# A change to a kernel

A Trainium2 kernel in raw Bass. Each change is traced through the code before it is run; then its result is given, and at the end why.

## The inputs

From the reference program:

~~~python
D_MODEL = 1024
BATCH = 1
SEQ = 2048
DEPTH = 1
HEAD_DIM = 64
A_HEADS = 8
B_HEADS = 8
B_KV_HEADS = 2
IDX_HEADS = 4
IDX_DIM = 64
TOPK_MAX = 256
WINDOW = 128
BLOCK = 128
N_BUCKETS = 32
MAX_DISTANCE = 128
D_FF = 3072
CONV_W = 3
LN_EPS = 1e-5
ALPHA = (2 * DEPTH) ** 0.25
BETA = (8 * DEPTH) ** -0.25
A_Q = A_HEADS * HEAD_DIM
A_KV = HEAD_DIM
IDX_Q = IDX_HEADS * IDX_DIM
IDX_K = IDX_DIM
IDX_W = IDX_HEADS
B_Q = B_HEADS * HEAD_DIM
B_KV = B_KV_HEADS * HEAD_DIM
GATE = 2 * D_MODEL
IN_SIZES = (A_Q, A_KV, A_KV, IDX_Q, IDX_K, IDX_W, B_Q, B_KV, B_KV, GATE)
IN_VALUE_SLOTS = (2, 8)
D_IN = sum(IN_SIZES)
SPLIT_POINTS = tuple(int(c) for c in np.cumsum(IN_SIZES)[:-1])
kernel_name = "hybrid_dsa_swa_sink_gated_deepnorm"
_drawn_inputs = setup_inputs
def setup_inputs(seed: int = 0) -> dict:
    key = jax.random.key(seed)
    ks = jax.random.split(key, 16)
    f32 = jnp.float32
    nrm = lambda k, shape, s: jax.random.normal(k, shape, f32) * s
    col_scale = jnp.concatenate([
        jnp.full((n,), BETA if idx in IN_VALUE_SLOTS else 1.0, f32)
        for idx, n in enumerate(IN_SIZES)])
    return {
        "x": nrm(ks[0], (BATCH, SEQ, D_MODEL), 1.0),
        "w_in": nrm(ks[1], (DEPTH, D_MODEL, D_IN), D_MODEL ** -0.5) * col_scale,
        "w_pa": nrm(ks[2], (DEPTH, A_Q, D_MODEL), A_Q ** -0.5 * BETA),
        "w_pb": nrm(ks[3], (DEPTH, B_Q, D_MODEL), B_Q ** -0.5 * BETA),
        "w_o": nrm(ks[4], (DEPTH, D_MODEL, D_MODEL), D_MODEL ** -0.5 * BETA),
        "attn_sinks": nrm(ks[5], (DEPTH, B_HEADS), 0.5),
        "rel_bias": nrm(ks[6], (N_BUCKETS, A_HEADS + B_HEADS), 0.5),
        "ln1_g": 1.0 + nrm(ks[7], (DEPTH, D_MODEL), 0.02),
        "ln1_b": nrm(ks[8], (DEPTH, D_MODEL), 0.02),
        "w_up": nrm(ks[9], (DEPTH, D_MODEL, 2 * D_FF), D_MODEL ** -0.5 * BETA),
        "conv_w": nrm(ks[10], (DEPTH, CONV_W, 2 * D_FF), CONV_W ** -0.5),
        "conv_b": nrm(ks[11], (DEPTH, 2 * D_FF), 0.02),
        "w_down": nrm(ks[12], (DEPTH, D_FF, D_MODEL), D_FF ** -0.5 * BETA),
        "ln2_g": 1.0 + nrm(ks[13], (DEPTH, D_MODEL), 0.02),
        "ln2_b": nrm(ks[14], (DEPTH, D_MODEL), 0.02),
    }
def setup_inputs(seed=0):
    import zlib
    import numpy as np
    out = dict(_drawn_inputs(seed))
    spreads = {}
    factors = {'w_pa': 4.281,
     'w_pb': 3.557,
     'w_o': 2.741,
     'attn_sinks': 29.528,
     'rel_bias': 7.048,
     'ln1_g': 7.754,
     'ln1_b': 8.184,
     'conv_b': 8.0,
     'ln2_g': 7.512,
     'ln2_b': 7.876}
    for name, (base, spread) in spreads.items():
        noise = np.random.default_rng([zlib.crc32(name.encode()), seed]).standard_normal(out[name].shape)
        drawn = base * np.exp(spread * noise) if base else spread * noise
        out[name] = __import__('jax').numpy.asarray(drawn.astype(out[name].dtype))
    for name, factor in factors.items():
        out[name] = (out[name] * factor).astype(out[name].dtype)
    return out
~~~

## The kernel

This version passes the check below. Parts that the changes do not touch are left out, as marked.

~~~python
from contextlib import ExitStack
import concourse.bass as bass
from concourse import mybir
ALU = mybir.AluOpType
ACT = mybir.ActivationFunctionType
AX = mybir.AxisListType
F32 = mybir.dt.float32
F32R = mybir.dt.float32r
BF16 = mybir.dt.bfloat16
I32 = mybir.dt.int32
P = 128
SEQ, DM, DH = 2048, 1024, 64
NB = SEQ // P
KT = DM // P
HEADS = 8
QW = HEADS * P
# ... lines 17 to 23 left out
C_QA, C_KA, C_QI, C_KI, C_WI, C_QB, C_KB, C_VB, C_G = 0, 512, 640, 896, 960, 964, 1476, 1604, 1732
D_IN = C_G + 2 * DM
NEG = -1.0e30
LOW = -3.0e38
CH = 512
NCH = SEQ // CH
# ... lines 30 to 41 left out
    def sb(self, name, shape, dt):
        return self.ctx.enter_context(self.nc.sbuf_tensor(f"{self.name}_{name}", shape, dt))
    def ps(self, name, shape, dt=F32):
# ... lines 45 to 56 left out
def stage_front(nc, xt, w_idx, w_main, rel, onehot, zt, mask, bands, ident, sca, khh, near, nearq, kva):
    with Stage(nc, "frt") as s:
# ... lines 59 to 79 left out
        wi = s.sb("wi", [P, NB, IDX_HEADS], F32)
# ... lines 81 to 89 left out
        row = first("row", [16, 2, BAND], F32)
# ... lines 91 to 106 left out
        S = {n: s.sem(n) for n in names}
# ... lines 108 to 111 left out
        work = [(n, c, min(CH, (n + 1) * P - c * CH)) for n in range(FIRST, NB) for c in range(-(-(n + 1) * P // CH))]
        upto = [sum(1 for n, c, w in work if n < 4 * (k + 1)) for k in range(NCH)]
# ... lines 114 to 186 left out
        def _(sp):
# ... lines 188 to 200 left out
            def store(j):
# ... lines 202 to 204 left out
                sp.dma_start(zt[r0:r0 + P, c0:c0 + CH], out[:, j % RO, :]).then_inc(S[f"st{j % RO}"], 16)
            def fetch():
# ... lines 207 to 210 left out
                sp.dma_start(kva[:], zt[C_KA:C_KA + P, :]).then_inc(S["pre"], 16)
                sp.wait_ge(S["sta"], 16 * HALF)
                sp.wait_ge(S["bst"], 32)
                for kind in range(2):
                    src = bass.AP(tensor=bands.tensor, offset=(16 + 8 * kind) * P * BAND + P - 1,
                                  ap=[[BAND - 1, P], [P * BAND, HEADS], [1, 2 * P]])
                    sp.dma_start(nearq[:, kind], src).then_inc(S["pre"], 16)
                    for step in range(2):
                        src = bass.AP(tensor=bands.tensor, offset=(8 * kind) * P * BAND + P - 1 + P * step,
                                      ap=[[BAND - 1, P], [P * BAND, HEADS], [1, P]])
                        sp.dma_start(near[:, kind, step, :].rearrange("p (h q) -> p h q", h=HEADS), src).then_inc(S["pre"], 16)
# ... lines 222 to 237 left out
            for m in range(2):
                sp.dma_start(bands[m], row[:, m, :].rearrange("h (o d) -> h o d", o=1)
                             .broadcast_to([16, P, BAND])).then_inc(S["bst"], 16)
# ... lines 241 to 335 left out
        def _(dve):
            n_dv = 0
            def link(ins):
                nonlocal n_dv
                n_dv += 1
                ins.then_inc(S["dv"], 1)
                return n_dv
# ... lines 343 to 372 left out
            def begin():
                dve.wait_ge(S["dg"], M)
                dve.wait_ge(S["limd"], NA + 1 + TURNS)
                for i in range(M):
# ... lines 377 to 379 left out
                    link(dve.tensor_scalar((gt, eq)[i % 2][:, 0:w], scores(i), 0.0, 0.0, ALU.is_ge, ALU.add, accum_out=cnt[:, i:i + 1]))
                dve.wait_ge(S["dv"], n_dv)
                dve.wait_ge(S["dv"], link(dve.tensor_scalar(neg[:], cnt[:], TOPK - 0.5, None, ALU.is_lt)))
                link(dve.tensor_scalar(step[:], neg[:], -2.0, 1.0, ALU.mult, ALU.add))
                dve.wait_ge(S["dv"], link(dve.tensor_scalar(neg1[:], neg[:], 1.0, None, ALU.mult)))
                link(dve.tensor_scalar(thr[:], neg1[:], 31, None, ALU.logical_shift_left))
                link(dve.tensor_copy(side[:, 0:ND], step[:, 0:ND]))
                link(dve.tensor_scalar(side[:, ND:M], step[:, ND:M], -1.0, None, ALU.mult))
                dve.wait_ge(S["dv"], n_dv)
                assert n_dv == dv_base
            def turn(t):
                v = link(dve.tensor_tensor(cand[:], thr[:], bits[:, t:t + 1].broadcast_to([P, M]), ALU.bitwise_or))
                assert v == dv_cand + PER * t
                dve.wait_ge(S["dv"], v)
                for i in range(ND):
# ... lines 395 to 397 left out
                    link(dve.tensor_scalar((gt, eq)[i % 2][:, 0:w], scores(i), cand[:, i:i + 1].bitcast(F32), 0.0,
# ... lines 399 to 401 left out
                dve.wait_ge(S["dv"], link(dve.tensor_tensor(dif[:], cnt[:], lim[:], ALU.subtract)))
                dve.wait_ge(S["dv"], link(dve.tensor_tensor(dif[:], dif[:], side[:], ALU.mult)))
                dve.wait_ge(S["dv"], link(dve.tensor_scalar(okm[:], dif[:], 0.0, -1.0, ALU.is_lt, ALU.add)))
                dve.wait_ge(S["dv"], link(dve.scalar_tensor_tensor(thr[:], okm[:], bits[:, t:t + 1], thr[:], ALU.bitwise_and, ALU.bitwise_or)))
            def adjust():
                assert n_dv == dv_turns
                dve.wait_ge(S["adj"], 1)
                for i in range(ND, M):
# ... lines 410 to 412 left out
                    link(dve.tensor_scalar((gt, eq)[i % 2][:, 0:w], scores(i), thr[:, i:i + 1].bitcast(F32), 0.0,
                                           ALU.is_gt, ALU.add, accum_out=cnt[:, i:i + 1]))
                dve.wait_ge(S["dv"], n_dv)
                v = link(dve.scalar_tensor_tensor(up1[:, ND:M], cnt[:, ND:M], TOPK - 0.5, step[:, ND:M], ALU.is_ge, ALU.mult))
                assert v == dv_above
                dve.wait_ge(S["adj"], 2)
            def keep(i):
                w = (blocks[i] + 1) * P
                src, t = scores(i), thr[:, i:i + 1].bitcast(F32)
                link(dve.tensor_scalar(eq[:, 0:w], src, t, None, ALU.is_equal))
                dve.wait_ge(S["dv"], link(dve.tensor_scalar(gt[:, 0:w], src, t, 0.0, ALU.is_gt, ALU.add, accum_out=cnt[:, i:i + 1])))
                link(dve.tensor_scalar(need[:, i:i + 1], cnt[:, i:i + 1], -1.0, float(TOPK), ALU.mult, ALU.add))
                dve.wait_ge(S["dv"], link(dve.tensor_tensor_scan(rank[:, 0:w], eq[:, 0:w], eq[:, 0:w], 0.0, ALU.add, ALU.max)))
                dve.wait_ge(S["dv"], link(dve.scalar_tensor_tensor(sel[:, 0:w], rank[:, 0:w], need[:, i:i + 1], eq[:, 0:w], ALU.is_le, ALU.mult)))
                dve.wait_ge(S["dv"], link(dve.tensor_tensor(sel[:, 0:w], sel[:, 0:w], gt[:, 0:w], ALU.add)))
# ... lines 428 to 450 left out
                    accumulate(j)
                    if j == len(work) - 1:
                        begin()
                elif op == "turn":
                    turn(j)
                elif op == "adjust":
                    adjust()
                elif op == "keep":
                    keep(j)
        @block.tensor
        def _(pe):
            def column(c, t, k):
                f0, w = t * P, min(P, WI - t * P)
                if t == 0 and k % 4 == 0:
                    pe.wait_ge(S["xld"], 2 * c + k // 4 + 1)
                    pe.wait_ge(S["iwl"], k // 4 + 1)
                if k == 0 and c:
                    pe.wait_ge(S["iq"], 3 * (c - 1) + t + 1)
                ins = split3(pe, acc[0:w, t, :], ih[:, k, f0:f0 + w], il[:, k, f0:f0 + w], xh[:, c % 2, k, :], xl[:, c % 2, k, :],
                             k == 0, k == KT - 1)
                if k == KT - 1:
                    ins.then_inc(S["cm"], 1)
            def score(g):
                n, c, w = work[g]
                q, n0 = n // 4, n % 4 * P
                pe.wait_ge(S["iq"], 3 * (q + 1))
                if g == 0:
                    pe.wait_ge(S["tev"], 1)
                for h in range(IDX_HEADS):
                    if g:
                        pe.wait_ge(S["rd"], IDX_HEADS * (g - 1) + h + 1)
                    pe.matmul(dots[:, h, 0:w], qst[:, q % 2, h, n0:n0 + P], khh[:, c * CH:c * CH + w], start=True, stop=False)
                    pe.matmul(dots[:, h, 0:w], qst[:, q % 2, h, n0:n0 + P], klo[:, c * CH:c * CH + w],
                              start=False, stop=True).then_inc(S["dm"], 1)
            def main(j, k):
                l, a = items[j]
                r = l % RW
                if k == 0:
                    pe.wait_ge(S["wld"], l + 1)
                    if x_load[j] < 4:
                        pe.wait_ge(S["xld"], 2 * (x_load[j] + 1))
                    else:
                        pe.wait_ge(S["xlp"], 2 * (x_load[j] - 3))
                    if j < 3:
                        pe.wait_ge(S["iq"], 3 * (NCH - 1) + j + 1)
                    elif j == 3:
                        pe.wait_ge(S["wiv"], NCH)
                    else:
                        pe.wait_ge(S["ev"], j - 3)
                ins = split3(pe, acc[:, j % 4, :], wh[:, r, k, :], wl[:, r, k, :], xh[:, a % 2, k, :], xl[:, a % 2, k, :],
                             k == 0, k == KT - 1)
                if k == KT - 1:
                    ins.then_inc(S["mm"], 1)
            for op, j, k in plan:
                if op == "col":
                    column(j, k // KT, k % KT)
                elif op == "tab":
                    pe.wait_ge(S["tl"], 48)
                    for m in range(2):
                        ins = pe.matmul(dots[0:16, m, 0:BAND], val[0:65, :], oh[0:65, m, :], start=True, stop=True)
                    ins.then_inc(S["tab"], 1)
                elif op == "wt":
                    pe.wait_ge(S["iev"], 3 * (j + 1))
                    if j:
                        pe.wait_ge(S["wiv"], j)
                    for n in range(4):
                        ins = pe.transpose(acc[:, 3, n * IDX_HEADS:(n + 1) * IDX_HEADS], wt[:, n * P:(n + 1) * P],
                                           ident[0:IDX_HEADS, 0:IDX_HEADS])
                    ins.then_inc(S["tr"], 1)
                elif op == "score":
                    score(j)
                elif op == "main":
                    main(j, k)
# ... lines 524 to 530 stand in the diff
        index = {b: i for i, b in enumerate(seq)}
        pairs = [2 if kind else n + 1 for kind, n in seq]
        first = [sum(pairs[:b]) for b in range(len(seq) + 1)]
        steps = [(b, i) for b in range(len(seq)) for i in range(pairs[b])]
        kr = s.sb("raw", [P, 2, QW], F32)
        qst = s.sb("qst", [P, NQ, QW], F32R)
        q2 = s.sb("q2", [P, NQ, QW], F32R)
        khh = s.sb("khh", [P, SEQ], F32R)
        klo = s.sb("klo", [P, SEQ], F32R)
        vhi = s.sb("vhi", [P, NB, P], F32R)
        vlo = s.sb("vlo", [P, NB, P], F32R)
        kbr = s.sb("kbr", [P, 2, 2, 2, P], F32)
        vbr = s.sb("vbr", [P, 2, 2, P], F32)
        khb, klb, vhb, vlb = (s.sb(n, [P, 6, 2, P], F32R) for n in ("khb", "klb", "vhb", "vlb"))
        bhi = s.sb("bhi", [P, 2, 2, QW], F32R)
        blo = s.sb("blo", [P, 2, 2, QW], F32R)
        bq = s.sb("bq", [P, 2, HEADS, 2 * P], BF16)
        msk = s.sb("msk", [P, 3, SEQ], BF16)
        cm = s.sb("cm", [P, 2 * P], BF16)
        cms = s.sb("cms", [P, P], BF16)
        idb = s.sb("idb", [P, P], BF16)
        idr = s.sb("idr", [P, P], F32R)
        nid = s.sb("nid", [P, P], F32)
        irep = s.sb("irep", [P, CH], BF16)
        ones = s.sb("ones", [P, P], F32R)
        junk = s.sb("junk", [P, 2, CH], BF16)
        mx = s.sb("mx", [P, HEADS, NCH], F32)
        mm8 = s.sb("mm8", [P, HEADS], F32)
        snk = s.sb("snk", [P, HEADS], F32)
        sq = s.ps("sq", [P, 2, CH])
        stp = s.ps("stp", [P, 2, QW])
        ov = s.ps("ov", [P, QW])
        banks = stp[:].rearrange("p a b -> p (a b)")
        names = ("lsn", "rnd", "kr", "kdone", "tp", "tpe", "vdone", "bhd", "bld", "c0", "c1", "c2", "cst",
                 "lq0", "lq1", "lm0", "lm1", "lm2", "lb0", "lb1", "qr", "qd", "kh", "kd", "vt", "vh", "vd", "sqd", "sqr", "dvl",
                 "dgd", "nm", "q2d", "std", "ex", "ph", "pl", "pv", "eva", "evd", "rc", "yd", "st0", "st1")
        S = {n: s.sem(n) for n in names}
        block = s.block()
        def tops_of(b):
            kind, n = seq[b]
            if kind:
                return [(h, 0) for h in range(0, HEADS, 2)]
            return [(h, c) for h in range(HEADS) for c in range(-(-(n + 1) * P // CH))]
        plan, later, pend = [], [], []
        for b, (kind, n) in enumerate(seq):
            pend.append([("q", b, 0)] + ([("kv", b, 0), ("vt", b, 0)] if kind else [])
                        + [("top", b, x) for x in tops_of(b)] + [("max", b, 0), ("spread", b, 0), ("spread", b, 1)])
        tick, nl, nv = 0, 0, 0
        asked, peaked, spread_at = {}, {}, {}
        def is_ready(op, b):
            n = seq[b][1]
            if op == "q":
                return b == len(asked) and (not asked or tick > asked[b - 1])
            if op == "kv":
                return n < 2 or nv >= first[index[1, n - 2] + 1]
            if op == "max":
                return b == 0 or b - 1 in spread_at and not pend[b - 1]
            if op == "spread":
                return tick >= peaked[b] + 2
            return tick >= asked[b] + 2
        while nv < len(steps):
            room, left = [], 2.2
            cur = steps[nl][0] if nl < len(steps) else len(seq)
            for b in range(min(len(seq), cur + NQ)):
                while pend[b] and left > 0.3 and is_ready(pend[b][0][0], b):
                    op, _, x = pend[b].pop(0)
                    if op == "q" or op == "kv":
                        asked[b] = tick
                        plan.append((op, b, x))
                        continue
                    room.append((op, b, x))
                    if op == "max":
                        peaked[b] = tick
                    elif op == "spread":
                        spread_at[b] = tick
                        left -= 0.5
                    elif op == "vt":
                        left = 0.0
                    else:
                        left -= 0.2 + (0.5 if seq[b][0] else min(CH, (seq[b][1] + 1) * P - x[1] * CH) / 1024.0)
            can = nl < len(steps) and not pend[steps[nl][0]] and spread_at[steps[nl][0]] + 1 < tick
            if can:
                plan.append(("logits", *steps[nl]))
                nl += 1
            plan += room[:1]
            if nv < (nl - LAG if can else nl):
                b, i = steps[nv]
                plan.append(("values", b, (i, 0)))
                plan += room[1:2]
                plan.append(("values", b, (i, 1)))
                plan += room[2:]
                nv += 1
                if i == pairs[b] - 1:
                    plan.append(("finish", b, 0))
                    later += [("invert", b, a) for a in range(4)] + [("scale", b, 0)]
            else:
                plan += room[1:]
            plan += later[:2]
            later = later[2:]
            tick += 1
        plan += later
        users, where = [], {}
        for op, b, x in plan:
            if op in ("top", "spread", "vt"):
                where[(op, b, x)] = len(users)
                users.append((op, b, x))
        tops = [u for u in users if u[0] == "top"]
        top_no = {u: i for i, u in enumerate(tops)}
        top_end = [1 + max(top_no[("top", b, x)] for x in tops_of(b)) for b in range(len(seq))]
        q_order = [b for op, b, x in plan if op == "q"]
        assert q_order == list(range(len(seq)))
        @block.sync
        def _(sp):
            def load_queries(b):
                kind, n = seq[b]
                c0 = C_QB if kind else C_QA
                if b >= 2:
                    sp.wait_ge(S["qd"], b - 1)
                for half in range(2):
                    sp.dma_start(kr[half * DH:(half + 1) * DH, b % 2, :].rearrange("p (h q) -> p h q", h=HEADS),
                                 zt[c0:c0 + HEADS * DH, n * P:(n + 1) * P].rearrange("(h d) q -> d h q", d=DH)
                                 ).then_inc(S[f"lq{b % 2}"], 16)
                if not kind and n >= 2:
                    i = masked.index(n)
# ... lines 655 to 677 stand in the diff
                    sp.dma_start(yt[kind, :, n * P:(n + 1) * P].rearrange("(a p) q -> p a q", p=P), y[:, b % 2]).then_inc(S[f"st{b % 2}"], 16)
            sp.wait_ge(S["st0"], 16 * NB)
            sp.wait_ge(S["st1"], 16 * NB)
        @block.gpsimd
        def _(pool):
            pool.memset(kbr[:], 0.0).then_inc(S["c1"], 1)
            pool.memset(vbr[:], 0.0).then_inc(S["c1"], 1)
            pool.memset(f32(klo[:]), 0.0).then_inc(S["c0"], 1)
            pool.memset(f32(klb[:]), 0.0).then_inc(S["c0"], 1)
            pool.memset(f32(khb[:]), 0.0).then_inc(S["c0"], 1)
            pool.memset(f32(vhi[:, :, DH:P]), 1.0).then_inc(S["c2"], 1)
            pool.memset(f32(vlo[:, :, DH:P]), 0.0).then_inc(S["c2"], 1)
            pool.memset(f32(vhb[:, :, :, DH:P]), 1.0).then_inc(S["c2"], 1)
            pool.memset(f32(vhb[:, 5, :, 0:DH]), 0.0).then_inc(S["c2"], 1)
            pool.memset(f32(vlb[:, :, :, DH:P]), 0.0).then_inc(S["c2"], 1)
            pool.memset(f32(vlb[:, 5, :, 0:DH]), 0.0).then_inc(S["c2"], 1)
            pool.memset(f32(ones[:]), 1.0).then_inc(S["c2"], 1)
            pool.memset(cms[:], NEG).then_inc(S["c2"], 1)
            pool.memset(cm[:], 0.0).then_inc(S["c0"], 1)
            pool.wait_ge(S["c0"], 4)
            pool.affine_select(out=cm[:], in_=cm[:], pattern=[[-1, 2 * P]], compare_op=ALU.is_ge, fill=NEG,
                               base=P, channel_multiplier=1).then_inc(S["c2"], 1)
            pool.wait_ge(S["c2"], 9)
            pool.memset(cms[:, 0:1], 0.0).then_inc(S["c2"], 1)
            pool.wait_ge(S["c2"], 10)
            pool.memset(f32(klo[DH:DH + 1]), 1.0).then_inc(S["c2"], 1)
            pool.wait_ge(S["c2"], 11)
            pool.memset(f32(klb[DH:DH + 1]), 1.0).then_inc(S["c2"], 1)
            pool.wait_ge(S["c2"], 12)
            for op, b, x in plan:
                if op == "logits":
                    k = first[b] + x
                    pool.wait_ge(S["ph"], k + 1)
                    pool.tensor_tensor(plo[:, k % PS, :], pf[:, k % PS, :], f32(phi[:, k % PS, :]), ALU.subtract).then_inc(S["pl"], 1)
                elif op == "scale":
                    pool.wait_ge(S["eva"], b + 1)
                    pool.wait_ge(S["evd"], b + 1)
                    pool.wait_ge(S["rc"], 4 * (b + 1))
                    pool.tensor_tensor(y[:, b % 2], y[:, b % 2], den[:, b % 2], ALU.mult).then_inc(S["yd"], 1)
        @block.scalar
        def _(act):
            def round_near(kind):
                if kind:
                    act.wait_ge(S["rnd"], 3)
                act.activation(bhi[:, kind], near[:, kind], ACT.Copy).then_inc(S["bhd"], 1)
            for half in range(2):
                act.activation(khh[half * DH:(half + 1) * DH], kva[0:DH], ACT.Copy).then_inc(S["kr"], 1)
            def queries(b):
                act.wait_ge(S[f"lq{b % 2}"], 32 * (b // 2 + 1))
                if b >= NQ:
                    act.wait_ge(S["std"], first[b - NQ + 1])
                act.activation(qst[:, b % NQ, :], kr[:, b % 2, :], ACT.Copy, scale=SCALE).then_inc(S["qr"], 1)
                act.activation(q2[0:DH, b % NQ, :], kr[0:DH, b % 2, :], ACT.Copy, scale=SCALE).then_inc(S["qr"], 1)
            def window_keys(n):
                act.wait_ge(S[f"lb{n % 2}"], 96 * (n // 2 + 1))
                act.wait_ge(S["c0"], 3)
                if n >= 2:
                    act.wait_ge(S["std"], first[index[1, n - 2] + 1])
                act.activation(khb[:, n % 2], kbr[:, n % 2, 0], ACT.Copy)
                act.activation(khb[:, 2 + n % 3], kbr[:, n % 2, 1], ACT.Copy).then_inc(S["kh"], 1)
            def window_values(n):
                act.wait_ge(S["vt"], n + 1)
                if n >= 2:
                    act.wait_ge(S["pv"], first[index[1, n - 2] + 1])
                src = sq[:, where[("vt", index[1, n], 0)] % 2, 0:2 * P].rearrange("p (v g d) -> p v g d", v=2, g=2)
                act.activation(vhb[:, n % 2, :, 0:DH], src[:, 0], ACT.Copy)
                act.activation(vhb[:, 2 + n % 3, :, 0:DH], src[:, 1], ACT.Copy).then_inc(S["vh"], 1)
            def exponential(k):
                act.wait_ge(S["std"], k + 1)
                if k == 0:
                    act.wait_ge(S["bld"], 2)
                    act.wait_ge(S["rnd"], 3)
                if k >= PS:
# ... lines 751 to 753 left out
                act.activation(phi[:, k % PS, :], pf[:, k % PS, :], ACT.Copy).then_inc(S["ph"], 1)
            def evict(b):
                act.wait_ge(S["pv"], first[b + 1])
                if b >= 2:
                    act.wait_ge(S[f"st{b % 2}"], 16 * (b // 2))
                oe = ov[:, 0:CH].rearrange("p (a e q) -> p a e q", a=2, e=2)
                for e in range(2):
                    rows = slice(e * DH, (e + 1) * DH)
                    act.activation(den[rows, b % 2, 0:2], oe[DH:P, :, e, :], ACT.Copy)
                    last = act.activation(y[rows, b % 2, 0:2], oe[0:DH, :, e, :], ACT.Copy)
                last.then_inc(S["eva"], 1)
            def round_values():
                for t in range(4):
                    act.wait_ge(S["tp"], t + 1)
                    src = banks[:, t * CH:(t + 1) * CH].rearrange("p (n c) -> p n c", n=4)
                    act.activation(vhi[:, 4 * t:4 * t + 4, 0:DH], src[:, :, DH:P], ACT.Copy).then_inc(S["tpe"], 1)
            for op, b, x in plan:
                if op == "q":
                    queries(b)
                    if b == 0:
                        round_near(0)
                        round_values()
                    elif b == 1:
                        round_near(1)
                elif op == "kv":
                    window_keys(seq[b][1])
                elif op == "vt":
                    window_values(seq[b][1])
                elif op == "logits":
                    exponential(first[b] + x)
                elif op == "spread":
                    act.wait_ge(S["nm"], 2 * b + x + 1)
                    act.activation(q2[DH:P, b % NQ, x * CH:(x + 1) * CH], sq[DH:P, where[(op, b, x)] % 2, :], ACT.Copy).then_inc(S["q2d"], 1)
                elif op == "finish":
                    evict(b)
        @block.vector
        def _(dve):
            links = 0
            def link(ins):
                nonlocal links
                links += 1
                ins.then_inc(S["dvl"], 1)
                dve.wait_ge(S["dvl"], links)
            def low_near(kind):
                dve.wait_ge(S["bhd"], kind + 1)
                dve.tensor_tensor(blo[:, kind], near[:, kind], f32(bhi[:, kind]), ALU.subtract).then_inc(S["bld"], 1)
            def low_values():
                for t in range(4):
                    dve.wait_ge(S["tpe"], t + 1)
                    src = banks[:, t * CH:(t + 1) * CH].rearrange("p (n c) -> p n c", n=4)
                    dve.tensor_tensor(vlo[:, 4 * t:4 * t + 4, 0:DH], src[:, :, DH:P], f32(vhi[:, 4 * t:4 * t + 4, 0:DH]),
                                      ALU.subtract).then_inc(S["vdone"], 1)
            for kind in range(2):
                dve.tensor_copy(bq[:, kind], nearq[:, kind]).then_inc(S["rnd"], 1)
            dve.tensor_copy(idb[:], ident[:]).then_inc(S["cst"], 1)
            dve.tensor_copy(idr[:], ident[:]).then_inc(S["cst"], 1)
            dve.tensor_scalar(nid[:], ident[:], -1.0, None, ALU.mult).then_inc(S["cst"], 1)
            dve.tensor_copy(irep[:].rearrange("p (a b) -> p a b", a=4),
                            ident[:].rearrange("p (a b) -> p a b", a=1).broadcast_to([P, 4, P])).then_inc(S["cst"], 1)
            dve.wait_ge(S["lsn"], 16)
            dve.tensor_copy(near[0:1, 1, 1, :].rearrange("p (h q) -> p h q", h=HEADS),
                            snk[0:1].rearrange("p (h o) -> p h o", o=1).broadcast_to([1, HEADS, P])).then_inc(S["rnd"], 1)
            dve.wait_ge(S["c0"], 3)
            dve.wait_ge(S["kr"], 1)
            dve.tensor_tensor(klo[0:DH], kva[0:DH], f32(khh[0:DH]), ALU.subtract).then_inc(S["kdone"], 1)
            dve.wait_ge(S["cst"], 4)
            dve.wait_ge(S["c2"], 12)
            def top(b, x):
                kind, n = seq[b]
                h, c = x
                i = top_no[("top", b, x)]
                k = where[("top", b, x)] % 2
                dve.wait_ge(S["sqd"], i + 1)
                if kind:
                    w = P * min(2, n + 1)
                    dve.tensor_reduce(mm8[:, h:h + 2], sq[:, k, :].rearrange("p (a b) -> p a b", a=2)[:, :, 0:w],
                                      AX.X, ALU.max).then_inc(S["sqr"], 1)
                    return
                w = min(CH, (n + 1) * P - c * CH)
                if n >= 2:
                    r = masked.index(n)
                    dve.wait_ge(S[f"lm{r % 3}"], 16 * (r // 3 + 1))
                    m = msk[:, r % 3, c * CH:c * CH + w]
                else:
                    m = cm[:, P - n * P:2 * P]
                if i >= 2:
                    dve.wait_ge(S["sqr"], i - 1)
                dve.tensor_tensor_reduce(junk[:, i % 2, 0:w], sq[:, k, 0:w], m, 1.0, 4 * NEG, ALU.add, ALU.max,
                                         mx[:, h, c:c + 1]).then_inc(S["sqr"], 1)
            def negmax(b):
                kind, n = seq[b]
                dve.wait_ge(S["sqr"], top_end[b])
                if kind:
                    link(dve.tensor_tensor(mm8[:], mm8[:], snk[:], ALU.max))
                else:
                    link(dve.tensor_reduce(mm8[:], mx[:, :, 0:-(-(n + 1) * P // CH)], AX.X, ALU.max))
                if b:
                    dve.wait_ge(S["nm"], 2 * b)
                dve.tensor_tensor(dg[:].rearrange("p (h q) -> p h q", h=HEADS),
                                  nid[:].rearrange("p (o q) -> p o q", o=1).broadcast_to([P, HEADS, P]),
                                  mm8[:].rearrange("p (h o) -> p h o", o=1).broadcast_to([P, HEADS, P]),
                                  ALU.mult).then_inc(S["dgd"], 1)
                dve.wait_ge(S["dgd"], b + 1)
            def evict(b):
                dve.wait_ge(S["pv"], first[b + 1])
                if b >= 2:
                    dve.wait_ge(S[f"st{b % 2}"], 16 * (b // 2))
                oe = ov[:, CH:QW].rearrange("p (a e q) -> p a e q", a=2, e=2)
                for e in range(2):
                    rows = slice(e * DH, (e + 1) * DH)
                    dve.tensor_copy(den[rows, b % 2, 2:4], oe[DH:P, :, e, :])
                    last = dve.tensor_copy(y[rows, b % 2, 2:4], oe[0:DH, :, e, :])
                last.then_inc(S["evd"], 1)
            for op, b, x in plan:
                kind, n = seq[b]
                if op == "q":
                    dve.wait_ge(S["qr"], 2 * (b + 1))
                    dve.scalar_tensor_tensor(qst[DH:P, b % NQ, :], kr[DH:P, b % 2, :], SCALE, f32(qst[DH:P, b % NQ, :]),
                                             ALU.mult, ALU.subtract).then_inc(S["qd"], 1)
                    if b == 0:
                        low_near(0)
                        low_values()
                    elif b == 1:
                        low_near(1)
                elif op == "kv":
                    dve.wait_ge(S["kh"], n + 1)
                    dve.tensor_tensor(klb[0:DH, n % 2], kbr[0:DH, n % 2, 0], f32(khb[0:DH, n % 2]), ALU.subtract)
                    dve.tensor_tensor(klb[0:DH, 2 + n % 3], kbr[0:DH, n % 2, 1], f32(khb[0:DH, 2 + n % 3]), ALU.subtract).then_inc(S["kd"], 1)
                elif op == "vt":
                    src = sq[:, where[(op, b, x)] % 2, 0:2 * P].rearrange("p (v g d) -> p v g d", v=2, g=2)
                    dve.wait_ge(S["vh"], n + 1)
                    dve.tensor_tensor(vlb[:, n % 2, :, 0:DH], src[:, 0], f32(vhb[:, n % 2, :, 0:DH]), ALU.subtract)
                    dve.tensor_tensor(vlb[:, 2 + n % 3, :, 0:DH], src[:, 1], f32(vhb[:, 2 + n % 3, :, 0:DH]), ALU.subtract).then_inc(S["vd"], 1)
                elif op == "top":
                    top(b, x)
                elif op == "max":
                    negmax(b)
                elif op == "finish":
                    evict(b)
                elif op == "invert":
                    if x < 2:
                        dve.wait_ge(S["eva"], b + 1)
                    else:
                        dve.wait_ge(S["evd"], b + 1)
                    dve.reciprocal(den[:, b % 2, x], den[:, b % 2, x]).then_inc(S["rc"], 1)
        @block.tensor
        def _(pe):
            for t in range(4):
                for j in range(4):
                    n = 4 * t + j
                    last = pe.transpose(banks[:, n * P:(n + 1) * P], kva[:, n * P:(n + 1) * P], ident[:])
                last.then_inc(S["tp"], 1)
            pe.wait_ge(S["kr"], 2)
            pe.wait_ge(S["rnd"], 2)
            pe.wait_ge(S["cst"], 4)
            def bank(u):
                r = where[u]
                if r >= 2:
                    op, b, x = users[r - 2]
                    if op == "top":
                        pe.wait_ge(S["sqr"], top_no[users[r - 2]] + 1)
                    elif op == "spread":
                        pe.wait_ge(S["q2d"], 2 * b + x + 1)
                    else:
                        pe.wait_ge(S["vd"], seq[b][1] + 1)
                return r % 2
            def top(b, x):
                kind, n = seq[b]
                h, c = x
                r = bank(("top", b, x))
                pe.wait_ge(S["qd"], b + 1)
                q = qst[:, b % NQ, :]
                if kind:
                    pe.wait_ge(S["kd"], n + 1)
                    w = P * min(2, n + 1)
                    for e in range(2):
                        o = 2 * P * e
                        if n:
                            pe.matmul(sq[:, r, o:o + P], q[:, (h + e) * P:(h + e + 1) * P], khb[:, 2 + (n - 1) % 3, h // 4, :], start=True, stop=False)
                            pe.matmul(sq[:, r, o:o + P], idb[:], bq[:, 1, h + e, 0:P], start=False, stop=True)
                        pe.matmul(sq[:, r, o + w - P:o + w], q[:, (h + e) * P:(h + e + 1) * P], khb[:, n % 2, h // 4, :], start=True, stop=False)
                        last = pe.matmul(sq[:, r, o + w - P:o + w], idb[:], bq[:, 1, h + e, P:2 * P], start=False, stop=True)
                else:
                    lo, w = c * CH, min(CH, (n + 1) * P - c * CH)
                    a = max(lo, (n - 1) * P)
                    last = pe.matmul(sq[:, r, 0:w], q[:, h * P:(h + 1) * P], khh[:, lo:lo + w], start=True, stop=a >= lo + w)
                    if a < lo + w:
                        off = a - (n - 1) * P
                        last = pe.matmul(sq[:, r, a - lo:w], idb[:], bq[:, 0, h, off:off + lo + w - a], start=False, stop=True)
                last.then_inc(S["sqd"], 1)
            def operands(b, i):
                kind, n = seq[b]
# ... lines 946 to 950 left out
            def logits(b, i):
                kind, n = seq[b]
# ... lines 953 to 955 left out
                if kind:
                    pe.wait_ge(S["kd"], n + 1)
# ... lines 958 to 985 left out
            def values(b, i, g):
                k = first[b] + i
                kind, n = seq[b]
# ... lines 989 to 1006 left out
            for op, b, x in plan:
                if op == "top":
                    top(b, x)
                elif op == "vt":
                    n = seq[b][1]
                    r = bank((op, b, x))
                    pe.wait_ge(S[f"lb{n % 2}"], 96 * (n // 2 + 1))
                    for v in range(2):
                        last = pe.transpose(sq[:, r, v * P:(v + 1) * P], vbr[:, n % 2, v, :], ident[:])
                    last.then_inc(S["vt"], 1)
                elif op == "spread":
# ... lines 1018 to 1020 left out
                    pe.matmul(sq[:, r, :], ones[:], dg[:, x * CH:(x + 1) * CH], start=True, stop=True).then_inc(S["nm"], 1)
# ... lines 1022 to 1025 left out
def stage_tail(nc, x, zt, yt, w_pa, w_pb, w_o, ln1_g, ln1_b, x1, w_up, conv_w, conv_b, w_down, ln2_g, ln2_b, ident, out):
    with Stage(nc, "tl") as s:
# ... lines 1028 to 1072 left out
        S = {n: s.sem(n) for n in names}
# ... lines 1074 to 1092 left out
        def _(sp):
            def load_unit(u):
# ... lines 1095 to 1101 left out
                for a in range(2):
                    r0 = C_G + a * DM + m * P
                    sp.dma_start(sg[:, u % R, a, :], zt[r0:r0 + P, q * TQ:(q + 1) * TQ]).then_inc(gl[u % R], 16)
# ... lines 1105 to 1134 left out
            for q in range(NQ):
                for m in range(KT):
# ... lines 1137 to 1139 left out
                    if q == 0:
# ... lines 1141 to 1143 left out
                        elif m < 6:
                            sp.dma_start(gb1[:, m - 4, :], (ln1_g, ln1_b)[m - 4].broadcast_to([P, DM])).then_inc(S["gb1"], 16)
# ... lines 1146 to 1165 left out
            sp.wait_ge(S["mo"], NB)
# ... lines 1167 to 1174 left out
            for i, v in enumerate((ln2_g, ln2_b)):
                sp.dma_start(gb2[:, i, :], v.broadcast_to([P, DM])).then_inc(S["gb2"], 16)
# ... lines 1177 to 1205 left out
        def _(act):
# ... lines 1207 to 1241 left out
            def round_x(q, g):
                b, half = g // 2, g % 2
                act.wait_ge(S["tr"], q * 2 * TB + g + 1)
                act.activation(xh[:, 4 * half:4 * half + 4, b * P:(b + 1) * P],
# ... lines 1246 to 1262 left out
            act.wait_ge(S["mo"], NB)
# ... lines 1264 to 1284 left out
        def _(dve):
            links = 0
            def link(ins):
                nonlocal links
                links += 1
                ins.then_inc(S["dvl"], 1)
                dve.wait_ge(S["dvl"], links)
# ... lines 1292 to 1311 left out
            def spread_of(o, stat, mv, b, done):
                for i in range(2):
                    last = dve.bn_stats(stat[:, b, i, :], o[:, i * CH:(i + 1) * CH])
                link(last)
                link(dve.bn_aggr(mv[:, b, :], stat[:, b]))
# ... lines 1317 to 1325 left out
            def norm1(q, t):
                v, o = TB * q + t, xr[:, t, :]
                dve.wait_ge(S["pw1"], v + 1)
                link(dve.scalar_tensor_tensor(o, o, mv1[:, t, 0:1], gb1[:, 0, :], ALU.subtract, ALU.mult))
# ... lines 1330 to 1338 left out
            def low_x(q, g):
                b, half = g // 2, g % 2
                dve.wait_ge(S["xhd"], q * 2 * TB + g + 1)
                dst = slice(4 * half, 4 * half + 4)
                dve.tensor_tensor(xl[:, dst, b * P:(b + 1) * P], ps[:, g % 4, :].rearrange("p (j f) -> p j f", j=4),
                                  f32(xh[:, dst, b * P:(b + 1) * P]), ALU.subtract).then_inc(S["xld"], 1)
            def conv(k, a):
# ... lines 1346 to 1353 left out
                link(dve.scalar_tensor_tensor(o[:, 1:TH], src[:, 0:TH - 1], w1, o[:, 1:TH], ALU.mult, ALU.add))
# ... lines 1355 to 1376 left out
            def norm2(q, b):
                o = acc[q % 2][:, b, :]
                dve.wait_ge(S["pw2"], q * TB + b + 1)
                link(dve.scalar_tensor_tensor(o, o, mv2[:, b, 0:1], gb2[:, 0, :], ALU.subtract, ALU.mult))
# ... lines 1381 to 1463 left out
        def _(pool):
            pool.wait_ge(S["mhd"], 1)
            for v in range(NB):
# ... lines 1467 to 1469 left out
            for v in range(NB):
# ... lines 1471 to 1473 left out
                if v > NB - TB:
# ... lines 1475 to 1478 left out
        def _(pe):
            def turn(q, g):
                b, half = g // 2, g % 2
                k = q * NS
                if half == 0:
# ... lines 1484 to 1488 left out
                for j in range(4):
                    kk = 4 * half + j
# ... lines 1491 to 1532 left out
            def fall(q, g, ch, blocks):
# ... lines 1534 to 1537 left out
                if p == 0:
                    pe.wait_ge(S["rd1"], NB)
# ... lines 1540 to 1607 left out
def build(nc, x, xt, w_idx, w_main, w_pa, w_pb, w_o, attn_sinks, rel_bias, ln1_g, ln1_b, w_up, conv_w, conv_b, w_down, ln2_g, ln2_b,
          onehot, out):
    zt = nc.dram_tensor("zt", (D_IN, SEQ), F32).ap()
    mask = nc.dram_tensor("mask", (NB, P, SEQ), BF16).ap()
    bands = nc.dram_tensor("bands", (2, 16, P, BAND), F32).ap()
    yt = nc.dram_tensor("yt", (2, HEADS * DH, SEQ), F32).ap()
# ... lines 1614 to 1619 left out
    with nc.sbuf_tensor("ident", [P, P], F32) as ident:
# ... lines 1621 to 1630 left out
        near, nearq = alias(("near", [P, 2, 2, QW], F32), ("nearq", [P, 2, HEADS, 2 * P], F32))
        pf, = alias(("pf", [P, 4, QW], F32))
        plo, phi, dg = alias(("plo", [P, 4, QW], F32R), ("phi", [P, 4, QW], F32R), ("dg", [P, QW], F32R))
        with nc.sbuf_tensor("area", [P, area], F32):
# ... lines 1635 to 1637 left out
            with nc.sbuf_tensor("strip", [P, SEQ], F32):
                stage_front(nc, xt, w_idx, w_main, rel_bias, onehot, zt, mask, bands, ident, sca, khh, near, nearq, kva)
                stage_attend(nc, zt, mask, attn_sinks[0], yt, ident, near, nearq, kva, pf, plo, phi, dg, y, den)
        stage_tail(nc, x[0], zt, yt, w_pa[0], w_pb[0], w_o[0], ln1_g, ln1_b, x1, w_up[0], conv_w[0], conv_b[0], w_down[0], ln2_g, ln2_b,
# ... lines 1642 to 1662 left out
def kernel(**inputs):
# ... lines 1664 to 1669 left out
    for name in _INS:
        a = _np.ascontiguousarray(inputs[name])
        if name == "w_in":
            wide = _np.concatenate([a[0, :, :C_QI], a[0, :, C_QB:]], axis=1)
            parts = {"xt": inputs["x"].reshape(NCH, CH, KT, P).transpose(0, 3, 2, 1),
# ... lines 1675 to 1690 left out
~~~

## The check

Each version is built for the chip and then run in the instruction-level simulator with its race detector on. The run must end, and the outputs must be finite and agree with the reference within bounds. A version can fail by a data race, a semaphore race, a deadlock, NaN or inf, wrong values, a read of memory that it has not written, or a refusal by the build. The simulator fills memory that was never written with NaN and refuses most reads of bytes that still belong to an earlier tile.

## Change 1, to the kernel above

~~~diff
--- before.py
+++ after.py
@@ -524,7 +524,7 @@
 def stage_attend(nc, zt, mask, sinks, yt, ident, near, nearq, kva, pf, plo, phi, dg, y, den):
     with Stage(nc, "att") as s:
         NQ, PS, LAG = 4, 4, 3
-        order = "1 4 8 12 w 0 w 15 w 2 w 14 w 3 w 13 w 5 w 11 w 6 w 10 w 7 w 9 w w w w".split()
+        order = "1 3 6 9 w 0 12 w w 15 w w 14 w w 13 w 2 11 w w 10 w 4 w 8 w 5 w w 7 w".split()
         near_blocks = iter(range(NB))
         seq = [(1, next(near_blocks)) if o == "w" else (0, int(o)) for o in order]
         masked = [n for kind, n in seq if not kind and n >= 2]
@@ -655,23 +655,27 @@
                     if i >= 3:
                         sp.wait_ge(S["std"], first[index[0, masked[i - 3]] + 1])
                     sp.dma_start(msk[:, i % 3, 0:(n + 1) * P], mask[n, :, 0:(n + 1) * P]).then_inc(S[f"lm{i % 3}"], 16)
-                if kind:
-                    if n >= 2:
-                        sp.wait_ge(S["kd"], n - 1)
-                        sp.wait_ge(S["vt"], n - 1)
-                    t0 = n * P
-                    for v in range(2):
-                        for half in range(2):
-                            sp.dma_start(kbr[half * DH:(half + 1) * DH, n % 2, v, :, v:P],
-                                         zt[C_KB:C_KB + P, t0 + v:t0 + P].rearrange("(g d) t -> d g t", g=2)).then_inc(S[f"lb{n % 2}"], 16)
-                        sp.dma_start(vbr[:, n % 2, v, v:P], zt[C_VB:C_VB + P, t0 + v:t0 + P]).then_inc(S[f"lb{n % 2}"], 16)
+            def load_near(n):
+                if n >= 2:
+                    sp.wait_ge(S["kd"], n - 1)
+                    sp.wait_ge(S["vt"], n - 1)
+                t0 = n * P
+                for v in range(2):
+                    for half in range(2):
+                        sp.dma_start(kbr[half * DH:(half + 1) * DH, n % 2, v, :, v:P],
+                                     zt[C_KB:C_KB + P, t0 + v:t0 + P].rearrange("(g d) t -> d g t", g=2)).then_inc(S[f"lb{n % 2}"], 16)
+                    sp.dma_start(vbr[:, n % 2, v, v:P], zt[C_VB:C_VB + P, t0 + v:t0 + P]).then_inc(S[f"lb{n % 2}"], 16)
             load_queries(0)
             sp.dma_start(snk[:], sinks.rearrange("(o h) -> o h", o=1).broadcast_to([P, HEADS])).then_inc(S["lsn"], 16)
+            load_queries(1)
             sp.wait_ge(S["c1"], 2)
-            load_queries(1)
+            load_near(0)
+            load_near(1)
             for op, b, x in plan:
                 if op == "q" and b + 2 < len(seq):
                     load_queries(b + 2)
+                elif op == "vt" and seq[b][1] + 2 < NB:
+                    load_near(seq[b][1] + 2)
                 elif op == "scale":
                     kind, n = seq[b]
                     sp.wait_ge(S["yd"], b + 1)
~~~

### Trace

1. The diff, in order.
   - `order` is a new permutation. It alters `seq`, `index`, `first`, `masked`, the generated `plan`, and through them many slots and semaphore counts in the attention stage.
   - The window loads into `kbr` and `vbr` (`lb0`, `lb1`) move from `load_queries` to `load_near(n)`.
   - `load_queries(1)` moves ahead of the `c1` wait, and `load_near(0)` and `load_near(1)` follow it.
   - Later near loads are issued at `vt` of block n, for n+2.

2. Contents of the order. The numbers are 1 3 6 9 0 12 15 14 13 2 11 10 4 8 5 7, sixteen distinct, and there are sixteen `w`. The indices are 0:1, 1:3, 2:6, 3:9, 4:w0, 5:0, 6:12, 7:w1, 8:w2, 9:15, 10:w3, 11:w4, 12:14, 13:w5, 14:w6, 15:13, 16:w7, 17:2, 18:11, 19:w8. Store totals stay at 16 per parity, so both final waits on `st0` and `st1` remain reachable.

3. Can `load_near` hang or overwrite? Load 2 comes at `vt` of window 0 and waits `kd` >= 1 and `vt` >= 1, produced by DVE and PE from load 0. Each load posts six DMAs, 96 per window. ACT and PE wait for `96 * (n // 2 + 1)`, and load n+2 cannot start before both have consumed load n. `kv` of window n is planned only after the values of window n-2, so after `vt` n-2. Load 15 comes at `vt` 13. The zeroed column 0 stays protected by `c1` >= 2. `load_queries(1)` touches only `kr` and the mask ring, so its earlier position closes.

4. Can the mask ring hang SP? `load_queries(b)` sits at `q` of b-2, where cur >= b-5. Block 12 (b=6) waits for block 3 (index 1), distance 5; 15 (9) waits on index 2; 11 (18) on 12; 7 (30) on 23. The queries of b are planned only once cur >= b-3, after those logits. A near load held behind such a wait belongs to a window whose predecessor's values are at or beyond that point. No cycle.

5. Next, the single buffers `mx` and `mm8`. Numeric tops write `mx[:, h, c:c + 1]`, and `negmax` reads `mx[:, :, 0:...]`. Can a later numeric top be planned before an earlier numeric max? `is_ready` asks only `tick >= asked[b] + 2` of a top, while max also needs both spreads of b-1, which are two ticks after that block's max. Nothing in the planner forbids it, so the ticks decide.

6. First trips. Block 0 tops at ticks 2 and 3, max at 3, spreads at 5. Block 1 max at 6; block 2 max at 12; block 3 max at 19. Window 0 max is at 23, and block 0 (index 5) finishes its eight tops at 24. Its max is at 25. Query 6 is asked at 24, so its tops begin at 26. This adjacent numeric pair closes by one tick.

7. Middle trips. Logits of index 6 run over ticks 38 to 50, index 9 over 57 to 72, and index 12 over 77 to 91. While w4 waits for its `kv`, tops of index 12 begin at 60; they write `mx`, w4 writes `mm8`, and the last numeric max, index 9, is already past. That overlap is harmless.

8. Indices 15 to 18, where two numeric blocks adjoin (2, then 11). Max 15 falls near tick 93, and `q` 16 is there too. `kv` of w7 needs nv >= `first[14]` = 80, reached after tick 96, so it is planned at 97. Query 17 was asked at 94: its eight tops (cost 0.575) take ticks 96 and 97. Query 18 is blocked by `left` and is asked at 98. w7 has `vt` at 99, three tops at 100, and the fourth plus max at 101. Max 17 needs spreads of 16, at 103. At 101 `left` is still 1.5 and index 18 is ready: tops (h0,c0), (h0,c1) go in. At 102 come (h0,c2), (h1,c0), (h1,c1). Max 17 is planned at 103, after them.

9. What does DVE wait for there? `negmax(17)` does `dve.wait_ge(S["sqr"], top_end[b])`, and `top_end[17]` counts through block 17's own last top only, met long before. Each numeric top i waits `sqr` >= i-1, which covers tops through i-2. With (h1,c1) as i, that leaves (h1,c0), number i-1, unwaited. It writes `mx[:, 1, 0:1]`, and `negmax(17)` reads `mx[:, :, 0:1]`, head 1 included. Evictions, inversions and logits between them carry no `sqr` wait. The Trainium skill's Vector engine page says that a same-engine read after write is not made safe by the DRAIN and needs a semaphore; it measured stale reads on directly adjacent instructions and notes one intervening op hides it, but that is no recorded order.

10. Does the exact tick matter? If the run shifts by a top or two, the last two tops before the max could be c1 and c2, and the overlap would be ordered through i-2. The overwrite would remain: block 2 would take head 0's maximum from block 11. A different shift enters `plo`/`phi` and the denominator alike and cancels in the division, with logits of moderate size, so values probably survive. In the hand schedule the unwaited pair does include c0.

11. Elsewhere: `khb` slots 2 + n % 3 are freed by the `std` wait on window n-2, and `kr` reuse by `qd`. These hold under the new order.

12. Forecast. The moved loads and the ring waits hold. The fault is the schedule: the tops of block 11 enter `mx` before the max of block 2 reads it, and the wait count covers only block 2's tops. The detector should report an unordered write and read of `mx`. The remaining doubt is the hand count of ticks and a benign slot alignment.

Verdict before the run: it fails with a data race (chance of passing: 27 in 100).

### Result

The version failed with a data race.

~~~text
RaceCondition: Single-core race (core 0)
READ(att_mx) without proper synchronization with prior op WRITE(att_mx) which is DVE instruction #1419, but this READ is only synchronized with DVE instructions through #1418.
Prior Instruction I-10841 : DVE TENSOR_TENSOR_REDUCE_ADD_MAX wait:S[att_sqr]>=234 out=[dt.bfloat16@att_junk_set+512:[[1024, 128], [1, 512]], dt.float32@att_mx_set+4:[[32, 128], [1, 1]]] in=[dt.float32@att_sq_set+512:[[1024, 128], [1, 512]], dt.bfloat16@att_msk_set+4096:[[6144, 128], [1, 512]], -4000000000000000000000000000000, 1] isa_opcode=174 verify=True op_name=TENSOR_TENSOR_REDUCE_ADD_MAX rd1_en=True subdim=0 shape=CustomDveShape.TTSS imm2=0.0 row=1 perf_max=0 stateful=False 
Current Instruction I-10847 : DVE TensorReduce wait:S[att_sqr]>=228 out=[dt.float32@att_mm8_set:[[8, 128], [1, 8]]] in=[dt.float32@att_mx_set:[[32, 128], [4, 8], [1, 1]]] op=AluOpType.max axis=AxisListType.X  update:S[att_dvl]++1
~~~

## Trying a fix

Step 9 found this. The write of `mx` waits 234, so it is top 235, block 11's (h1,c0); the read waits 228, `top_end[17]`, for block 2. The planner must hold every top until `max` of b-1, which also protects `mm8` for windows.

~~~diff
--- before.py
+++ after.py
@@ -588,4 +588,6 @@
             if op == "spread":
                 return tick >= peaked[b] + 2
+            if op == "top" and b and b - 1 not in peaked:
+                return False
             return tick >= asked[b] + 2
         while nv < len(steps):
~~~

Maxima are planned in order, so no later top can enter `mx` or `mm8` early, and the `dvl` and `dgd` waits of `negmax` order the next writes. Earlier blocks never wait for later tops, so the planner should end. The new plan shifts the bank slots and the places of stores and loads; their counts are derived from it. A second fault of the new order, or one in left-out lines, remains the doubt. Chance of passing: 84 in 100.

The patched version passed the check.

The pass confirms that the race is gone under the patched plan; the patched version was not run on a chip. The patch cures the fault but adds more order than needed. "must hold every top until `max` of b-1" is false: numeric tops write `mx`, a window's max uses `mm8`, so a numeric top need not wait for a window's max. That harmless overlap of step 7 is given up. The `mm8` protection was not tested alone.

## Why change 1 failed

The deciding rule, from the code and the message, is that `top_end[b]` reaches only through b's last top, while `mx` has one copy. A later block's tops planned after that last top and before the max are therefore outside its wait, and they overwrite what the max has still to read.

On a chip, issue order itself lets block 11 replace block 2's maxima; the softmax shift may cancel, so the size of the harm is not run. The Vector engine page says one intervening op removed the stale read, so the reported timing pair alone may be harmless.

In the original order the schedule, not a wait, likely kept such tops behind the max.

The trace in hindsight. Step 9 decided the case: its open write and its wait through i-2 are what the detector reported.

A recount of the planner confirms the ticks of step 6, its margin of one tick included. Step 7 has one false tick: query 12 is asked at 55, so the tops of index 12 begin at 57, not at 60. Its conclusion stands, because the max of index 9 is at 53.

The later absolute ticks are not confirmed by the message, but step 8's relative order is. The result settles step 10's alignment doubt: h1c0 was the open write, with h1c1 issued behind it. Step 10's cancelling shift remains a guess, not run. The patched version has neither the race nor the overwrite.

To carry over. When a generated schedule is reordered, check each single scratch buffer, here `mx`, for a later block's writes planned before the reduction that they would overwrite. A semaphore count raised to cover those writers would order them, but the values would still be replaced: such writes must come after the reduction, or the buffer needs another copy.
